# A change to a kernel

A Trainium2 kernel in Tile. Each change is traced through the code before it is run; then its result is given, and at the end why.

## The inputs

From the reference program:

~~~python
D_MODEL = 1024
BATCH = 1
SEQ = 256
DEPTH = 2
D_FF = 2816
DSA_HEADS = 4
DSA_HEAD_DIM = 128
IDX_HEADS = 8
IDX_DIM = 64
TOPK_MAX = 256
RWKV_HEADS = 8
RWKV_HEAD_DIM = 64
RWKV_WIDTH = RWKV_HEADS * RWKV_HEAD_DIM
DECAY_LORA = 64
AAA_LORA = 64
GATE_LORA = 128
RWKV_GN_EPS = 64e-5
DIFF_HEADS = 4
DIFF_QK_DIM = 64
DIFF_V_DIM = 2 * DIFF_QK_DIM
N_BRANCH = 3
BRANCH_WIDTH = 512
Q_BLOCK = 128
NORM_EPS = 1e-6
A_QKV = DSA_HEADS * DSA_HEAD_DIM
A_IQ = IDX_HEADS * IDX_DIM
DSA_SEGMENTS = (A_QKV, A_QKV, A_QKV, A_IQ, IDX_DIM, IDX_HEADS)
RWKV_SEGMENTS = (RWKV_WIDTH, RWKV_WIDTH, RWKV_WIDTH, DECAY_LORA, AAA_LORA, GATE_LORA)
DIFF_SEGMENTS = (DIFF_HEADS * 2 * DIFF_QK_DIM, DIFF_HEADS * 2 * DIFF_QK_DIM, DIFF_HEADS * DIFF_V_DIM)
GATE_COLS = N_BRANCH * D_MODEL
GROUP_SEGMENTS = (sum(DSA_SEGMENTS), sum(RWKV_SEGMENTS), sum(DIFF_SEGMENTS), GATE_COLS)
D_IN = sum(GROUP_SEGMENTS)
RWKV_STREAM = sum(RWKV_SEGMENTS)
kernel_name = 'hybrid_dsa_rwkv7_diffattn_block'
~~~

The reference program's inputs, by name, type and shape:

~~~text
x: float32 [1, 256, 1024]
ffn1_norm_pre: float32 [2, 1024]
ffn1_norm_post: float32 [2, 1024]
ffn1_w_gate: float32 [2, 1024, 2816]
ffn1_w_up: float32 [2, 1024, 2816]
ffn1_w_down: float32 [2, 2816, 1024]
mix_norm_pre: float32 [2, 1024]
mix_norm_post: float32 [2, 1024]
w_in: float32 [2, 1024, 8520]
rwkv_mu: float32 [2, 1792]
rwkv_w0: float32 [2, 512]
rwkv_w_up: float32 [2, 64, 512]
rwkv_a0: float32 [2, 512]
rwkv_a_up: float32 [2, 64, 512]
rwkv_g_up: float32 [2, 128, 512]
rwkv_k_k: float32 [2, 512]
rwkv_k_a: float32 [2, 512]
rwkv_r_k: float32 [2, 512]
rwkv_ln_w: float32 [2, 512]
rwkv_ln_b: float32 [2, 512]
diff_lambda_q1: float32 [2, 64]
diff_lambda_k1: float32 [2, 64]
diff_lambda_q2: float32 [2, 64]
diff_lambda_k2: float32 [2, 64]
diff_subln: float32 [2, 128]
w_branch: float32 [2, 3, 512, 1024]
w_out: float32 [2, 1024, 1024]
ffn2_norm_pre: float32 [2, 1024]
ffn2_norm_post: float32 [2, 1024]
ffn2_w_gate: float32 [2, 1024, 2816]
ffn2_w_up: float32 [2, 1024, 2816]
ffn2_w_down: float32 [2, 2816, 1024]
~~~

## The kernel

This version passes the check below. Parts that the changes do not touch are left out, as marked.

~~~python
import math
from contextlib import ExitStack, contextmanager
import numpy as np
import concourse.bass as bass
from concourse import mybir
F32 = mybir.dt.float32
F32R = mybir.dt.float32r
I32 = mybir.dt.int32
AF = mybir.ActivationFunctionType
OP = mybir.AluOpType
AX = mybir.AxisListType
D = 1024
T = 256
DEPTH = 2
FF = 2816
EPS = 1e-6
RING = 4
EXTRA = 7
WARM = 13, 6
LAG = 2
SHARE = 3
PLACE = {"ffn1": 8, "mix": 48, "ffn2": 8}
GN_EPS = 64e-5
CDEC = math.exp(-0.5)
C_Q, C_K, C_V, C_QI, C_KI = 0, 512, 1024, 1536, 2048
C_RW = 2120
C_DQ, C_DK, C_DV = 3912, 4424, 4936
C_G = 5448
NEG = -1.0e30
LOW = -3.0e38
USED = -3.4e38
class Block:
    def __init__(self, tc, ins, out, ctx):
        self.tc, self.nc, self.ins, self.out = tc, tc.nc, ins, out
        self.cst = self.pool(ctx, "cst")
        self.xp = self.pool(ctx, "xp")
        self.x = [None, None]
        self.hp = self.pool(ctx, "hp")
        self.rawp = self.pool(ctx, "rawp", 2)
        self.pool(ctx, "line").tile([128, 16], F32, name="line")
        self.ring = self.pool(ctx, "ring", RING)
        self.prm = self.pool(ctx, "prm")
        self.gbp = self.pool(ctx, "gbp", 2)
        self.junk = self.pool(ctx, "junk", 2)
        self.sq = self.pool(ctx, "sq", 1)
        self.st = self.pool(ctx, "st", 4)
        self.pool(ctx, "line2").tile([128, 8], F32, name="line")
        self.dr = self.pool(ctx, "dr", 2, space=bass.MemoryType.DRAM)
        self.acc = self.pool(ctx, "acc", 3, space=bass.MemoryType.PSUM)
        self.rwp = self.pool(ctx, "rwp", 3, space=bass.MemoryType.PSUM)
        self.atp = self.pool(ctx, "atp", 2, space=bass.MemoryType.PSUM)
        self.turn = self.splits = self.share = 0
        self.later, self.jobs = [], []
        self.last = self.tr = self.dma = self.after_load = self.small = None
        self.first = ()
        self.consts = self.constants()
        next(self.consts)
    def pool(self, ctx, name, bufs=1, **kw):
        if "space" not in kw:
            kw["reuse_waits"] = "tile"
        return ctx.enter_context(self.tc.tile_pool(name=name, bufs=bufs, **kw))
    def pn(self):
        return self.tc.high_priority(offset=6000000)
    def p0(self):
        return self.tc.high_priority(offset=4000000)
    def pe(self):
        return self.tc.high_priority(offset=3000000)
    def p1(self):
        return self.tc.high_priority(offset=2000000)
    @contextmanager
    def behind(self, *ins):
        with ExitStack() as c:
            for i in ins:
                if i is not None:
                    c.enter_context(self.tc.issue_after(i.ins))
            yield
    def bank(self, pool, name="ps"):
        return pool.tile([128, 512], F32, name=name, tag="b")
    def wide(self):
        self.turn += 1
        return self.bank((self.acc, self.rwp)[self.turn % 2])
    def constants(self):
        nc, c = self.nc, self.cst
        def t(shape, name, dt=F32):
            return c.tile(shape, dt, name=name)
        jz = self.gbp.tile([128, D], F32, name="jf", tag="gb")
        nc.vector.memset(jz[:, 128:384], 0.0)
        self.zero = jz[:, 128:384].bitcast(mybir.dt.bfloat16)
        jf = jz[:, :128]
        with self.pn():
            nc.gpsimd.iota(jf, pattern=[[1, 128]], base=0, channel_multiplier=-1, allow_small_or_imprecise_dtypes=True)
        def cmp(name, op):
            m = t([128, 128], name)
            nc.vector.tensor_scalar(m, jf, 0.0, None, op0=op)
            return m
        with self.pn():
            self.ident = cmp("ident", OP.is_equal)
        self.one = t([128, 1], "one")
        nc.vector.memset(self.one, 1.0)
        self.mhalf = t([128, 8], "mhalf")
        nc.vector.memset(self.mhalf, -0.5)
        yield
        self.mstrict = cmp("mstrict", OP.is_lt)
        self.mT = t([128, 2, 128], "mT")
        nc.vector.tensor_scalar(self.mT[:, 0, :], jf, 0.0, None, op0=OP.is_gt)
        nc.vector.tensor_scalar(self.mT[:, 1, :], jf, 0.0, None, op0=OP.is_ge)
        def blk(d, m):
            nc.gpsimd.memset(m, 1.0)
            v = m.rearrange("p (b c) -> p b c", c=d)
            nb = 128 // d
            nc.gpsimd.affine_select(out=v, in_=v, compare_op=OP.is_ge, fill=0.0, base=0,
                                    pattern=[[-d, nb], [0, d]], channel_multiplier=1)
            nc.gpsimd.affine_select(out=v, in_=v, compare_op=OP.is_ge, fill=0.0, base=d - 1,
                                    pattern=[[d, nb], [0, d]], channel_multiplier=-1)
            return m
        b64 = blk(64, t([128, 128], "blk64"))
        self.diag16 = blk(16, t([128, 128], "blk16"))
        self.bd = b64
        self.lev = [self.diag16, blk(32, t([128, 128], "blk32")), b64]
        self.even = t([128, 4, 2, 16], "even")
        nc.vector.memset(self.even, 0.0)
        d8 = self.diag16.rearrange("p (b x) -> p b x", x=16)
        nc.vector.tensor_add(self.even[:, :, 0, :], d8[:, 0:4], d8[:, 4:8])
        self.bones = t([128, 2], "bones")
        nc.vector.tensor_copy(self.bones, b64.rearrange("p (h c) -> p h c", c=64)[:, :, 0])
        self.id2 = t([64, 128], "id2")
        nc.vector.tensor_copy(self.id2[:, 0:64], self.ident[0:64, 0:64])
        nc.vector.tensor_copy(self.id2[:, 64:128], self.ident[0:64, 0:64])
        def causal(name, keep, fill):
            m = t([128, 256], name)
            nc.gpsimd.memset(m, keep)
            nc.gpsimd.affine_select(out=m[:, 128:256], in_=m[:, 128:256], compare_op=OP.is_ge, fill=fill, base=0,
                                    pattern=[[-1, 128]], channel_multiplier=1)
            return m
        self.cmS = causal("cmS", 0.0, LOW)
        t([128, 8], "line")
    def keep_warm(self, n):
        with self.pn(), self.behind(self.tr):
            ps = self.bank(self.acc)
            for _ in range(n):
                self.nc.tensor.matmul(ps, self.zero[:, :128], self.zero, start=True, stop=True)
    def tick(self):
        for job in list(self.jobs):
            with self.p1(), self.behind(self.last, self.small):
                if next(job, job) is job:
                    self.jobs.remove(job)
    def drain(self, *jobs):
        while any(j in self.jobs for j in jobs):
            self.tick()
    def start(self, job):
        self.jobs.append(job)
        return job
    def mm(self, *a, **k):
        self.small = self.nc.tensor.matmul(*a, **k)
    def tpose(self, *a, **k):
        self.small = self.nc.tensor.transpose(*a, **k)
    def load(self, src, k, n):
        raw = self.rawp.tile([128, 2048], F32, name="raw", tag="raw")
# ... lines 159 to 169 left out
    def split(self, src, k, n, pool=None):
        pool = pool or self.ring
        hi = pool.tile([128, 1024], F32R, name="wh", tag="wh")[:, :k * n].rearrange("p (k n) -> p k n", n=n)
        lo = pool.tile([128, 1024], F32R, name="wl", tag="wl")[:, :k * n].rearrange("p (k n) -> p k n", n=n)
        with self.p0(), self.behind(*(self.first if self.last is None else ())):
            self.splits += 1
            pair = self.split_to(hi, lo, src, self.nc.gpsimd if self.share and self.splits % self.share == 0 else None)
        if self.last is None:
            self.first = pair
        return hi, lo
    def split_to(self, hi, lo, src, engine=None):
        return self.nc.scalar.copy(hi, src), (engine or self.nc.vector).tensor_sub(lo, src, hi.bitcast(F32))
    def mm3(self, ps, xh, xl, wh, wl, first, last, weights_stationary):
        mm = self.nc.tensor.matmul
        if weights_stationary:
            mm(ps, wh, xl, start=first, stop=False)
            mm(ps, wh, xh, start=False, stop=False)
            self.last = mm(ps, wl, xh, start=False, stop=last)
        else:
            mm(ps, xl, wh, start=first, stop=False)
            mm(ps, xh, wh, start=False, stop=False)
            self.last = mm(ps, xh, wl, start=False, stop=last)
    def run_skew(self, steps, head=0, tail=0):
        n = len(steps)
        order = [(t, i) for t in range(2) for i in range(head)]
        order += [(t, i) for i in range(head, n - tail) for t in range(2)]
        order += [(t, i) for t in range(2) for i in range(n - tail, n)]
        held = {}
        for j, (t, i) in enumerate(order):
            if self.later and (head and j == head - 1 or tail and j == len(order) - 1):
                self.later.pop(0)()
            if t == 0:
                wait = RING <= i < head or i >= n - tail
                held[i] = steps[i][0](self.extra if wait else self.ring)
            steps[i][1](t, held[i])
            self.tick()
    def steps_b(self, rows, n, ksteps, xk, psum, done=None):
        per = max(1, min(1024 // n, ksteps))
        steps, ps, raws = [], {}, {}
        nb = (n + 511) // 512
        def mk(k0):
            def ld(pool):
                if k0 % (2 * per) == 0:
                    kk = min(2 * per, ksteps - k0)
                    raws[0] = self.load(rows(k0, kk), kk, n)
                o = k0 % (2 * per)
                return self.split(raws[0][:, o:o + per, :], per, n, pool)
            def go(t, w):
                if k0 == 0:
                    ps[t] = [psum() for _ in range(nb)]
                for kk in range(per):
                    xh, xl = xk(k0 + kk, t)
                    for b in range(nb):
                        c0, c1 = b * 512, min(n, b * 512 + 512)
                        self.mm3(ps[t][b][:, :c1 - c0], xh, xl, w[0][:, kk, c0:c1], w[1][:, kk, c0:c1],
                                 k0 + kk == 0, k0 + kk == ksteps - 1, False)
                if k0 + per == ksteps and done is not None:
                    done(t, ps[t])
            return ld, go
        for k0 in range(0, ksteps, per):
            steps.append(mk(k0))
        return steps
    def load_a(self, w, c0, n):
        return self.load(w[:, c0:c0 + n], 8, n)
    def gemm_a(self, raw, n, ps):
        for j in range((n + 127) // 128):
            m = min(128, n - j * 128)
            wh, wl = self.split(raw[:, :, j * 128:j * 128 + m], 8, m)
            for k in range(8):
                self.mm3(ps[:m, j * 256:(j + 1) * 256], self.hh[:, k, :], self.hl[:, k, :],
                         wh[:, k, :], wl[:, k, :], k == 0, k == 7, True)
                if k % 8 == 7:
                    self.tick()
# ... lines 243 to 256 left out
    def bcast(self, row, n, pool, tag, name):
        g = pool.tile([128, n], F32, name=name, tag=tag)
        with self.p0(), self.behind(self.dma):
            self.nc.sync.dma_start(g, bass.AP(tensor=row.tensor, offset=row.offset, ap=[[0, 128], [1, n]]))
        return g
    def rstd(self, parts, width):
        nc = self.nc
        ss = self.st.tile([128, 2], F32, name="ss")
        s = 1.0 / math.sqrt(width)
        for i, p in enumerate(parts):
            j = self.sq.tile([128, 512], mybir.dt.bfloat16, name="junk")
            nc.scalar.activation(j, p, AF.Square, scale=s, accum_out=ss[:, i:i + 1])
        r = self.st.tile([128, 1], F32, name="rstd")
        nc.vector.tensor_scalar(r, ss[:, 0:1], ss[:, 1:2], EPS, op0=OP.add, op1=OP.add)
        nc.gpsimd.tensor_tensor(r, r, self.mhalf[:, 0:1], op=OP.pow)
        return r
    def pre_norm(self, t):
# ... lines 274 to 283 left out
        with self.pn():
            xs = [self.x[t][:, h * 512:(h + 1) * 512] for h in range(2)]
            r = self.rstd(xs, D)
            for h in range(2):
                xn = self.junk.tile([128, 512], F32, name="xn")
                nc.vector.scalar_tensor_tensor(xn, xs[h], r, g[:, h * 512:(h + 1) * 512], op0=OP.mult, op1=OP.mult)
                xns.append(xn)
        def rest():
            with self.pn(), self.behind(self.last):
                for h in range(2):
                    ps = self.bank(self.atp).rearrange("p (k c) -> p k c", c=128)
                    for k in range(4):
                        self.tr = nc.tensor.transpose(ps[:, k, :], xns[h][:, k * 128:(k + 1) * 128], self.ident)
                    sl = (slice(None), slice(h * 4, h * 4 + 4), slice(t * 128, t * 128 + 128))
                    pair = self.split_to(self.hh[sl], self.hl[sl], ps)
                if self.last is None:
                    self.first = pair
# ... lines 301 to 304 left out
    def new_h(self):
        o = PLACE[self.phases[0][0]]
        self.h = self.hp.tile([128, 16 * T + 40], F32R, name="h")[:, o - 8:o - 8 + 16 * T].rearrange(
            "p (k a c) -> p k a c", k=8, a=2)
        self.hl, self.hh = self.h[:, :, 0, :], self.h[:, :, 1, :]
    def hx(self, k, t):
        s = slice(t * 128, t * 128 + 128)
        return self.hh[:, k, s], self.hl[:, k, s]
    def post_norm(self, t, ps, g, factor):
        nc = self.nc
        with self.pn():
            r = self.rstd(ps, D)
            for h in range(2):
                s = slice(h * 512, h * 512 + 512)
                y = self.junk.tile([128, 512], F32, name="xn")
                nc.vector.scalar_tensor_tensor(y, ps[h], r, g[:, s], op0=OP.mult, op1=OP.mult)
                nc.vector.scalar_tensor_tensor(self.x[t][:, s], y, factor, self.x[t][:, s], op0=OP.mult, op1=OP.add)
                if not self.phases:
                    nc.sync.dma_start(self.out[0, t * 128:t * 128 + 128, s], self.x[t][:, s])
        self.pre_norm(t)
    def ffn(self, l, p, ctx):
# ... lines 326 to 330 left out
        gh = [gp.tile([128, 2, T], F32R, name=f"gh{i}") for i in range(11)]
        gl = [gp.tile([128, 2, T], F32R, name=f"gl{i}") for i in range(11)]
        gate = {}
        def gate_done(t, ps):
            gate[t] = ps[0]
        def up_done(t, ps):
            with self.p1():
                a = self.junk.tile([128, 512], F32, name="xn")
                nc.scalar.activation(a, gate[t], AF.Silu)
                nc.vector.tensor_mul(a, a, ps[0])
                tr = self.bank(self.atp).rearrange("p (k c) -> p k c", c=128)
                for k in range(4):
                    nc.tensor.transpose(tr[:, k, :], a[:, k * 128:(k + 1) * 128], self.ident)
                for q in range(2):
                    s = slice(t * 128, t * 128 + 128)
                    self.split_to(gh[q][:, :, s], gl[q][:, :, s], tr[:, 2 * q:2 * q + 2, :])
        def rows(w):
            return lambda k0, k: w[k0 * 128:(k0 + k) * 128, 0:512]
        acc = self.wide
        self.run_skew(self.steps_b(rows(wg), 512, 8, self.hx, acc, gate_done)
                      + self.steps_b(rows(wu), 512, 8, self.hx, acc, up_done), head=8 if self.last is not None else 4)
        for b in range(2, 11):
            rg = self.load_a(wg, b * 256, 256)
            ru = self.load_a(wu, b * 256, 256)
            a, u = self.junk.tile([128, 512], F32, name="xn"), up.tile([128, 512], F32, name="un")
# ... lines 356 to 363 left out
        def gx(k, t):
            s = slice(t * 128, t * 128 + 128)
            return gh[k // 2][:, k % 2, s], gl[k // 2][:, k % 2, s]
        self.run_skew(self.steps_b(lambda k0, k: wd[k0 * 128:(k0 + k) * 128, :], D, 22, gx, acc,
                                   lambda t, ps: self.post_norm(t, ps, gpost, 0.5)), tail=EXTRA)
    def params(self, l):
        nc, ins, prm = self.nc, self.ins, self.prm
        rows = self.ep.tile([128, 512], F32, name="prow", tag="s")[:34, :128]
        r = 0
        with self.p0(), self.behind(self.dma):
# ... lines 374 to 376 left out
            self.wau = prm.tile([128, 512], F32, name="wau")
            nc.sync.dma_start(self.wau[0:64, :], ins["rwkv_w_up"][l])
            nc.sync.dma_start(self.wau[64:128, :], ins["rwkv_a_up"][l])
            self.gup = prm.tile([128, 512], F32, name="gup")
# ... lines 381 to 385 left out
        lq = self.ep.tile([128, 512], F32, name="lq", tag="s")[:, :256].rearrange("p (a c) -> p a c", c=64)
# ... lines 387 to 390 left out
        with self.p1():
            ps = self.bank(self.atp)
            nc.tensor.transpose(ps[:, :34], rows, self.ident[:34, :34])
            col = prm.tile([128, 34], F32, name="col")
# ... lines 395 to 397 left out
            self.omu = prm.tile([128, 14], F32, name="omu")
            nc.vector.tensor_scalar(self.omu, self.mu, -1.0, 1.0, op0=OP.mult, op1=OP.add)
            self.oka = prm.tile([128, 4], F32, name="oka")
            nc.vector.tensor_scalar(self.oka, self.k_a, -1.0, 1.0, op0=OP.mult, op1=OP.add)
            self.rkb = prm.tile([128, 4, 2], F32, name="rkb")
            nc.vector.tensor_tensor(self.rkb, self.bones[:, None, :].to_broadcast([128, 4, 2]),
                                    self.r_k[:, :, None].to_broadcast([128, 4, 2]), op=OP.mult)
            pr = self.ep.tile([128, 512], F32, name="lpr", tag="s")[:, :128].rearrange("p (a c) -> p a c", c=64)
            lv = lq.rearrange("p (a b) c -> p a b c", b=2)
            nc.vector.tensor_tensor(pr, lv[:, :, 0, :], lv[:, :, 1, :], op=OP.mult)
            e = prm.tile([128, 2], F32, name="lam2")
            nc.vector.tensor_reduce(e, pr, axis=AX.X, op=OP.add)
            self.lam2 = e
    def mixer(self, l, ctx):
# ... lines 412 to 415 left out
        for t in range(2):
            d = self.dr.tile([128, D], F32, name=f"xd{t}")
            nc.sync.dma_start(d, self.x[t])
            xd.append(d)
        acc = lambda: self.bank(self.acc)
        va, vd = (self.xp.tile([128, 2, 512], F32, name=n, tag=tag) for n, tag in (("va", "x0"), ("vd", "x1")))
        def rows(c0):
            return lambda k0, k: w[k0 * 128:(k0 + k) * 128, c0:c0 + 512]
        def keep(dst):
            def f(t, ps):
                with self.pe():
                    nc.scalar.copy(dst[:, t, :], ps[0])
            return f
        wb = ins["w_branch"][l]
        gates, mx, kept = {}, {}, {}
        def gate(n, t, h):
            if n != 1 and (n, h) != (0, 0):
                return self.ep.tile([128, 512], F32, name="g", tag="s")
            key, o = (n, t if n == 1 else 0), h if n == 1 else t
            if not o:
                kept[key] = (self.tp.tile([128, 1024], F32, name="g1", tag="qk", bufs=4) if n == 1 else
                             self.xp.tile([128, 1024], F32, name="g0", tag="x0"))
            return kept[key][:, o * 512:o * 512 + 512]
        def gate_steps(n, h, acc=acc):
            def gate_done(t, ps):
                with self.pe():
                    gates[n, t, h] = gate(n, t, h)
                    nc.scalar.copy(gates[n, t, h], ps[0])
            return self.steps_b(rows(C_G + n * D + h * 512), 512, 8, self.hx, acc, gate_done)
        self.ep = self.pool(ctx, "ep", 10, side="right")
# ... lines 446 to 453 left out
        self.tp = self.pool(c2, "tp", 2)
# ... lines 455 to 460 left out
        def cols(c0, tag):
            d = self.tp.tile([128, 4, T], F32, name=tag, tag="qk", bufs=4)
            for b in range(2):
                raw = self.load_a(w, c0 + b * 256, 256)
                ps = acc()
                self.gemm_a(raw, 256, ps)
                with self.pe():
                    nc.scalar.copy(d[:, 2 * b:2 * b + 2, :], ps.rearrange("p (j c) -> p j c", c=T))
            return d
        self.gp = None
        st = {}
        self.share = SHARE
        st["qi"] = cols(C_QI, "qi")
        raw = self.load_a(w, C_KI, 72)
        ps = acc()
        self.gemm_a(raw, 72, ps)
        with self.pe():
            st["kw"] = self.tp.tile([128, 512], F32, name="kw", tag="rl", bufs=1)[:72, :T]
# ... lines 479 to 482 left out
        st["k"] = cols(C_K, "k")
        self.run_skew(self.steps_b(rows(C_DV), 512, 8, self.hx, acc, keep(vd)))
        st["dq"] = cols(C_DQ, "dq")
        while "scored" not in st:
# ... lines 487 to 489 left out
        for n, h in ((1, 0), (1, 1), (0, 0), (0, 1), (2, 1)):
            self.run_skew(gate_steps(n, h))
        self.share = 0
        self.drain(rwkv)
        c1.__exit__(None, None, None)
        self.gp = self.pool(ctx, "gp", side="right")
        def pieces(y):
            return lambda k, t: tuple(p[k // 2][:, k % 2, t * 128:t * 128 + 128] for p in y)
        yb = self.new_y(self.gp)
        with self.p1():
            for i in range(2):
                self.split_to(yb[0][i], yb[1][i], st["yb"][:, 2 * i:2 * i + 2, :])
        def proj_steps(n, y, prev=None, last=False, acc=acc):
            def proj_done(h):
                def f(t, ps):
                    with self.p1():
                        g = gates[n, t, h]
                        nc.vector.tensor_mul(g, g, ps[0])
                        if prev is not None:
                            nc.vector.tensor_add(g, g, gates[prev, t, h])
                        if last:
                            tr = self.bank(self.atp).rearrange("p (k c) -> p k c", c=128)
                            for k in range(4):
                                nc.tensor.transpose(tr[:, k, :], g[:, k * 128:(k + 1) * 128], self.ident)
                            mx[t, h] = [self.ep.tile([128, 4, 128], F32R, name=n, tag="s") for n in ("mh", "ml")]
                            self.split_to(*mx[t, h], tr)
                return f
            out = []
            for h in range(2):
                src = lambda k0, k, h=h: wb[n, k0 * 128:(k0 + k) * 128, h * 512:h * 512 + 512]
                out += self.steps_b(src, 512, 4, pieces(y), acc, proj_done(h))
            return out
        self.drain(dsa, diff)
        with self.p1(), self.behind(self.exp):
            for g in gates.values():
                nc.scalar.activation(g, g, AF.Sigmoid)
        self.run_skew(proj_steps(1, yb))
        self.run_skew(proj_steps(0, st["ya"], prev=1))
        for t in range(2):
            self.x[t] = self.xp.tile([128, D], F32, name=f"xr{t}", tag=f"x{t}")
            nc.sync.dma_start(self.x[t], xd[t])
        gpost = self.bcast(ins["mix_norm_post"][l], D, self.gbp, "gb", "gpost")
        c2.__exit__(None, None, None)
        self.extra = self.pool(ctx, "extra", EXTRA)
        steps = proj_steps(2, st["yc"], prev=0, last=True, acc=self.wide)
        wo = ins["w_out"][l]
        steps += self.steps_b(lambda k0, k: wo[k0 * 128:(k0 + k) * 128, :], D, 8,
                              lambda k, t: tuple(p[:, k % 4, :] for p in mx[t, k // 4]), self.wide,
                              lambda t, ps: self.post_norm(t, ps, gpost, 1.0))
        self.run_skew(steps, tail=EXTRA)
    def new_y(self, pool):
        return [[pool.tile([128, 2, T], F32R, name=n, tag="y", bufs=8 if pool is self.gp else 4) for _ in range(2)]
                for n in ("yh", "yl")]
    def softmax(self, lm, n, S, name):
        nc = self.nc
        nm = self.st.tile([128, 4], F32, name="nm" + name)
        sm = self.st.tile([128, 4], F32, name="sm" + name)
        nc.vector.tensor_reduce(nm[:, :n], lm, axis=AX.X, op=OP.max, negate=True)
        for i in range(n):
            self.exp = nc.scalar.activation(lm[:, i, :], lm[:, i, :], AF.Exp, bias=nm[:, i:i + 1], accum_out=sm[:, i:i + 1])
        nc.vector.reciprocal(sm[:, :n], sm[:, :n])
        return sm
    def dsa(self, st, va):
        nc = self.nc
        qi, kw = st["qi"], st["kw"]
        ki = self.tp.tile([128, T], F32, name="ki", bufs=1)
        ps = self.bank(self.atp)
        self.mm(ps[:, :T], self.id2, kw[0:64, :], start=True, stop=True)
        nc.scalar.copy(ki, ps[:, :T])
        wi = self.tp.tile([128, 2, 8], F32, name="wi", bufs=1)
        ps = self.bank(self.atp)
# ... lines 561 to 564 left out
        for t in range(2):
            S = 128 * (t + 1)
            o = 256 - S
            ts = slice(t * 128, t * 128 + 128)
            sc = self.tp.tile([128, S], F32, name="sc", tag="sc", bufs=2)
            for g in range(2):
# ... lines 571 to 576 left out
                for b, ps in enumerate(pss):
                    rl = self.tp.tile([128, 512], F32, name="rl", tag="rl", bufs=1)[:, :2 * S].rearrange("p (j s) -> p j s", s=S)
# ... lines 579 to 584 left out
            for _ in range(8):
                m8 = self.st.tile([128, 8], F32, name="m8")
# ... lines 587 to 595 left out
        pt0 = self.tp.tile([128, 4, T], F32, name="pt0", tag="pt0", bufs=1)
        pt1 = self.tp.tile([128, 4, 128], F32, name="pt1", tag="pt1", bufs=1)
        for t in range(2):
            S = 128 * (t + 1)
            ts = slice(t * 128, t * 128 + 128)
            lm = self.tp.tile([128, 1024], F32, name="lm", tag="lm", bufs=1)[:, :4 * S].rearrange("p (j s) -> p j s", s=S)
            for h2 in range(2):
                yield
                ps = self.bank(self.atp)[:, :2 * S].rearrange("p (j s) -> p j s", s=S)
                for j in range(2):
                    self.mm(ps[:, j, :], q[:, 2 * h2 + j, ts], k[:, 2 * h2 + j, :S], start=True, stop=True)
                nc.vector.scalar_tensor_tensor(lm[:, 2 * h2:2 * h2 + 2, :], ps, 128 ** -0.5,
                                               sel[t][:, None, :].to_broadcast([128, 2, S]), op0=OP.mult, op1=OP.add)
            rs = self.softmax(lm, 4, S, "a")
            for h in range(4):
                nc.scalar.mul(lm[:, h, :], lm[:, h, :], rs[:, h:h + 1])
            for _ in range(LAG + t):
                yield
            for s in range(t + 1):
                yield
                ps = self.bank(self.atp).rearrange("p (h c) -> p h c", c=128)
                for h in range(4):
                    self.tpose(ps[:, h, :], lm[:, h, s * 128:s * 128 + 128], self.ident)
                nc.scalar.copy(pt0[:, :, ts] if s == 0 else pt1, ps)
        y = st["ya"] = self.new_y(self.y2)
        for h2 in range(2):
            yield
            ps = self.bank(self.atp).rearrange("p (j c) -> p j c", c=T)
            for j in range(2):
                h = 2 * h2 + j
                hs = slice(h * 128, h * 128 + 128)
                self.mm(ps[:, j, :], va[:, 0, hs], pt0[:, h, :], start=True, stop=False)
                self.mm(ps[:, j, 128:], va[:, 1, hs], pt1[:, h, :], start=False, stop=True)
            self.split_to(y[0][h2], y[1][h2], ps)
        st["attended"] = True
    def diff(self, st, vd):
        nc = self.nc
        while "attended" not in st:
            yield
        q, k = st["dq"], st["dk"]
        e = self.lam2
        with self.behind(self.exp):
            nc.scalar.activation(e, e, AF.Exp)
        yts = []
        lam = self.prm.tile([128, 1], F32, name="lam")
        nc.vector.tensor_scalar(lam, e[:, 0:1], e[:, 1:2], self.li, op0=OP.subtract, op1=OP.add)
        for t in range(2):
            S = 128 * (t + 1)
            o = 256 - S
            ts = slice(t * 128, t * 128 + 128)
            pt0 = self.tp.tile([128, 4, 128], F32, name="dpt0", tag="pt0", bufs=1)
            pt1 = self.tp.tile([128, 4, 128], F32, name="dpt1", tag="pt1", bufs=1) if t else None
            for h2 in range(2):
                lm = self.tp.tile([128, 1024], F32, name="lm", tag="lm", bufs=1)[:, :4 * S].rearrange(
# ... lines 650 to 652 left out
                for j in range(2):
                    for mp in range(2):
                        rw = slice(mp * 64, mp * 64 + 64)
                        self.mm(pss[mp][:, j, :], q[rw, 2 * h2 + j, ts], k[rw, 2 * h2 + j, :S], start=True, stop=True)
                for mp, ps in enumerate(pss):
                    nc.vector.scalar_tensor_tensor(lm[:, 2 * mp:2 * mp + 2, :], ps, 0.125,
                                                   self.cmS[:, None, o:].to_broadcast([128, 2, S]),
                                                   op0=OP.mult, op1=OP.add)
                rs = self.softmax(lm, 4, S, "d")
                for j in range(2):
                    p0, p1 = lm[:, j, :], lm[:, 2 + j, :]
                    nc.vector.tensor_scalar(p1, p1, rs[:, 2 + j:3 + j], lam, op0=OP.mult, op1=OP.mult)
                    nc.vector.scalar_tensor_tensor(p0, p0, rs[:, j:j + 1], p1, op0=OP.mult, op1=OP.subtract)
# ... lines 666 to 680 left out
            ss = self.st.tile([128, 4], F32, name="dss")
            for h in range(4):
                j = self.sq.tile([128, 512], mybir.dt.bfloat16, name="junk")
# ... lines 684 to 686 left out
            yt = self.junk.tile([128, 512], F32, name="yt", tag="xn").rearrange("p (h c) -> p h c", c=128)
# ... lines 688 to 691 left out
        for _ in range(2 * LAG):
# ... lines 693 to 704 left out
    def rwkv_in(self, w, l, st):
        nc = self.nc
        def shifted(dst, m0):
            raw = self.load_a(w, C_RW + m0 * 128, 256)
            ps = self.bank(self.acc)
            self.gemm_a(raw, 256, ps)
            with self.pe():
                for j in range(2):
                    z, p = dst[j], ps[:, j * T:(j + 1) * T]
                    nc.scalar.mul(z, p, self.omu[:, m0 + j:m0 + j + 1])
                    nc.vector.scalar_tensor_tensor(z[:, 1:T], p[:, 0:T - 1], self.mu[:, m0 + j:m0 + j + 1], z[:, 1:T],
                                                   op0=OP.mult, op1=OP.add)
        wa = self.rs.tile([128, T], F32, name="wa", bufs=1)
        sg = self.rs.tile([128, T], F32, name="sg", bufs=1)
        shifted([wa, sg], 12)
        strip = self.rs.tile([128, 16, 16], F32, name="strip", tag="q", bufs=8)
        halves = [dict(hf=hf, sg=sg) for hf in range(2)]
        self.start(self.rwkv_lora(halves, wa, sg))
        for hf, h in enumerate(halves):
            for n, m0 in (("k", 4), ("v", 8), ("r", 0)):
                d = self.ep.tile([128, 2, T], F32, name=n, tag="s")
# ... lines 726 to 729 left out
        def job():
            yield from self.rwkv_pre(halves[1], strip)
            while "ready" not in halves[0]:
                yield
            Z = yield from self.rwkv_solve(list(zip(halves[0]["up"], halves[1]["up"])), strip)
            yield from self.rwkv(halves, Z, l, st)
        return self.start(job())
    def rwkv_lora(self, halves, wa, sg):
        nc = self.nc
        nc.scalar.activation(wa[0:64, :], wa[0:64, :], AF.Tanh)
        nc.scalar.activation(sg, sg, AF.Sigmoid)
        for hf, h in enumerate(halves):
            yield
            if hf:
                pair = self.yp.tile([128, 4, T], F32, name="lora", tag="yb")
                h["sw"], h["a"] = pair[:, 0:2, :], pair[:, 2:4, :]
            else:
                for n in ("sw", "a"):
                    h[n] = self.ep.tile([128, 2, T], F32, name=n, tag="s")
            pss = [self.bank(self.rwp).rearrange("p (j c) -> p j c", c=T) for _ in range(2)]
            for j in range(2):
                pr = 2 * hf + j
                for ps, rows in zip(pss, (slice(0, 64), slice(64, 128))):
                    self.mm(ps[:, j, :], self.wau[rows, pr * 128:pr * 128 + 128], wa[rows, :],
                                     start=True, stop=True)
            for dst, ps, bias in ((h["sw"], pss[0], self.w0), (h["a"], pss[1], self.a0)):
                for j in range(2):
                    nc.scalar.activation(dst[:, j, :], ps[:, j, :], AF.Sigmoid, bias=bias[:, 2 * hf + j:2 * hf + j + 1])
    def rwkv_pre(self, h, strip):
        nc = self.nc
        hf, r, k, v, sw, a = (h[n] for n in ("hf", "r", "k", "v", "sw", "a"))
        E = lambda name: self.ep.tile([128, 2, T], F32, name=name, tag="s")
        vt = h["vt"] = self.rs.tile([128, 2, 256], F32, name="vt", bufs=2)
        ps = self.bank(self.rwp).rearrange("p (c j x) -> p c j x", c=2, j=2)
        for c in range(2):
            for j in range(2):
                self.tpose(ps[:, c, j, :], v[:, j, c * 128:c * 128 + 128], self.ident)
        nc.scalar.copy(vt, ps.rearrange("p c j x -> p c (j x)"))
        kk = E("kk")
        for j in range(2):
            nc.scalar.mul(kk[:, j, :], k[:, j, :], self.k_k[:, 2 * hf + j:2 * hf + j + 1])
        sq = E("sq")
        nc.scalar.activation(sq, kk, AF.Square)
        for _ in range(LAG):
            yield
        nb = self.bank(self.rwp)
        for c in range(2):
            for j in range(2):
                self.mm(nb[:, c * 4 + j * 2:c * 4 + j * 2 + 2], sq[:, j, c * 128:c * 128 + 128], self.bones,
                                 start=True, stop=True)
        rn = self.st.tile([128, 8], F32, name="rn")
        nc.vector.tensor_scalar_max(rn, nb[:, :8], 1e-24)
        nc.gpsimd.tensor_tensor(rn, rn, self.mhalf, op=OP.pow)
        rnb = [self.rs.tile([128, 256], F32, name="rnb", tag="q", bufs=8) for _ in range(2)]
        for c in range(2):
            nc.gpsimd.tensor_copy(rnb[c].rearrange("p (h x) -> p h x", x=64),
                                  rn[:, c * 4:c * 4 + 4, None].to_broadcast([128, 4, 64]))
        kp = E("kp")
        for j in range(2):
            i = 2 * hf + j
            nc.vector.tensor_scalar(kp[:, j, :], a[:, j, :], self.k_a[:, i:i + 1], self.oka[:, i:i + 1],
                                    op0=OP.mult, op1=OP.add)
        nc.vector.tensor_mul(kp, kp, k)
        rk = E("rk")
        nc.vector.tensor_mul(rk, r, kp)
        for _ in range(2 * LAG):
            yield
        nb = self.bank(self.rwp)
        for c in range(2):
            for j in range(2):
                self.mm(nb[:, c * 4 + j * 2:c * 4 + j * 2 + 2], rk[:, j, c * 128:c * 128 + 128],
                                 self.rkb[:, 2 * hf + j, :], start=True, stop=True)
        bn = h["bn"] = self.rs.tile([128, 8], F32, name="bn", bufs=2)
        nc.vector.tensor_copy(bn, nb[:, :8])
        cs = E("cs")
        for j in range(2):
            for c in range(2):
                s = slice(c * 128, c * 128 + 128)
                nc.vector.tensor_tensor_scan(cs[:, j, s], self.one.to_broadcast([128, 128]), sw[:, j, s], 0.0,
                                             op0=OP.mult, op1=OP.add)
        cm = self.rs.tile([128, 4], F32, name="cm", bufs=2)
        c4 = cs.rearrange("p j (c x) -> p (j c) x", x=128)
        nc.vector.tensor_copy(cm, c4[:, :, 63])
        nc.vector.tensor_tensor(c4, c4, cm[:, :, None].to_broadcast([128, 4, 128]), op=OP.subtract)
        nc.vector.tensor_sub(sw, cs, sw)
        sp = h["sp"] = self.rs.tile([128, 2], F32, name="sp", bufs=2)
        cmv = cm.rearrange("p (j c) -> p j c", c=2)
        dsum = self.rs.tile([128, 2], F32, name="dsum", bufs=2)
        nc.vector.tensor_add(dsum, cs[:, :, 127], cmv[:, :, 1])
        yield
        ps = self.bank(self.rwp).rearrange("p (j c) -> p j c", c=T)
        for j in range(2):
            for c in range(2):
                self.tpose(ps[:, j, c * 128:c * 128 + 128], rnb[c][:, j * 128:j * 128 + 128], self.ident)
        nc.vector.tensor_mul(kk, kk, ps)
        nc.vector.tensor_mul(a, a, kk)
        nc.scalar.activation(sp, dsum, AF.Exp, scale=-CDEC)
        e2 = E("e2")
        nc.scalar.activation(e2, cs, AF.Exp, scale=CDEC)
        nc.scalar.activation(sw, sw, AF.Exp, scale=-CDEC)
        nc.scalar.activation(cs, cs, AF.Exp, scale=-CDEC)
        bk = self.gbp.tile([128, 2, 2, T], F32, name=f"bk{hf}", tag="gb")
        beta, kappa = h["beta"], h["kappa"] = bk[:, 0], bk[:, 1]
        nc.vector.tensor_mul(beta, a, e2)
        ar = h["ar"] = [self.arp.tile([128, 2, 2, 128], F32, name=f"ar{c}", tag="s") for c in range(2)]
        for c in range(2):
            s = slice(c * 128, c * 128 + 128)
            nc.vector.scalar_tensor_tensor(ar[c][:, :, 0, :], kk[:, :, s], -1.0, sw[:, :, s], op0=OP.mult, op1=OP.mult)
        for _ in range(2 * LAG):
            yield
        h["up"] = [self.lp.tile([128, 4, 128], F32, name=f"up{i}", tag="s") for i in range(3)]
        yield
        pss = [self.bank(self.rwp).rearrange("p (u x) -> p u x", x=128) for _ in range(2)]
        for u in range(4):
            c, j = u // 2, u % 2
            for b in range(2):
                rw = slice(b * 64, b * 64 + 64)
                self.mm(pss[b][:, u, :], ar[c][rw, j, 0, :], beta[rw, j, c * 128:c * 128 + 128], start=True, stop=True)
        for b, ps in enumerate(pss):
            if b:
                yield
            L = self.lp.tile([128, 4, 128], F32, name="L", tag="s")
            nc.vector.tensor_tensor(L, ps, self.mstrict[:, None, :].to_broadcast([128, 4, 128]), op=OP.mult)
            tmp = self.lp.tile([128, 4, 128], F32, name="tmp", tag="s")
            nc.vector.tensor_tensor(tmp, L, self.diag16[:, None, :].to_broadcast([128, 4, 128]), op=OP.mult)
            q = 2 * hf + b
            nc.vector.tensor_reduce(strip[:, 4 * q:4 * q + 4, :], tmp.rearrange("p u (g x) -> p u x g", x=16),
                                    axis=AX.X, op=OP.add)
# ... lines 858 to 862 left out
        for c in range(2):
            s = slice(c * 128, c * 128 + 128)
            nc.vector.tensor_tensor(ar[c][:, :, 1, :], r[:, :, s], cs[:, :, s], op=OP.mult)
        h["ready"] = True
    def rwkv_solve(self, Ls, strip):
        nc = self.nc
        S = lambda name: self.rs.tile([128, 16, 16], F32, name=name, tag="q", bufs=8)
        d1 = self.dr.tile([16, 128, 16], F32, name="d1")
# ... lines 871 to 875 left out
        for i in range(1, 16):
            p = pr[:, :i, :i]
            nc.vector.tensor_tensor(p, X[:, :i, :i].rearrange("p j c -> p c j"),
                                    lb[:, i:i + 1, :i].to_broadcast([128, i, i]), op=OP.mult)
            nc.vector.tensor_reduce(X[:, i, :i], p, axis=AX.X, op=OP.add)
            if i % 2 == 0:
                    yield
        nc.vector.tensor_copy(XT, X.rearrange("p i c -> p c i"))
        d2 = self.dr.tile([16, 128, 16], F32, name="d2")
        nc.sync.dma_start(d2.rearrange("u (b i) c -> (u b) i c", i=16), XT)
        zs = S("zs")
        nc.sync.dma_start(zs, d2.rearrange("u t c -> t u c"))
        d3 = self.dr.tile([1024, 16], F32, name="d3")
        nc.sync.dma_start(d3.rearrange("(b i) c -> b i c", i=16), X[0:128:2])
        xs = self.rs.tile([128, 8, 16], F32, name="xs", tag="q", bufs=8)
        nc.sync.dma_start(xs, d3.rearrange("(v p) c -> p v c", p=128))
        d16 = self.diag16.rearrange("p (b x) -> p b x", x=16)[:, None, :, :].to_broadcast([128, 4, 8, 16])
        even = self.even.rearrange("p b h x -> p (b h) x")[:, None].to_broadcast([128, 4, 8, 16])
        Zs, Ts = [], []
        yield
        for q in range(4):
            Zs.append(self.ep.tile([128, 4, 128], F32, name="Z", tag="s"))
            nc.vector.tensor_tensor(Zs[q].rearrange("p u (g x) -> p u g x", x=16),
                                    zs[:, 4 * q:4 * q + 4, None, :].to_broadcast([128, 4, 8, 16]), d16, op=OP.mult)
            if q < 2:
                Ts.append(self.ep.tile([128, 4, 128], F32, name="T", tag="s"))
                nc.gpsimd.tensor_tensor(Ts[q].rearrange("p v (g x) -> p v g x", x=16),
                                        xs[:, 4 * q:4 * q + 4, None, :].to_broadcast([128, 4, 8, 16]), even, op=OP.mult)
            yield
        for i, mask in enumerate(self.lev):
# ... lines 906 to 909 left out
            for g in range(2):
                yield
                if i:
                    zc = self.ep.tile([128, 4, 128], F32, name="zc", tag="s")
                    for e in range(2):
                        nc.scalar.copy(flat(zc, e), half(Zs[2 * g + e], 0))
                    ps = self.bank(self.rwp).rearrange("p (v x) -> p v x", x=128)
                    for n in range(4):
# ... lines 918 to 920 left out
                for n in range(4):
                    u = 2 * (n % 2)
                    self.mm(ps[:, n, :], Ls[i][g][:, n, :], half(Zs[2 * g + n // 2][:, u:u + 2], 1),
                                     start=True, stop=True)
                W = self.lp.tile([128, 4, 128], F32, name="W", tag="s")
                nc.vector.tensor_tensor(W, ps, mask[:, None].to_broadcast([128, 4, 128]), op=OP.mult)
                Ws.append(W)
            for g in range(2):
                yield
                m = 64 if i == 2 else 128
                ps = self.bank(self.rwp).rearrange("p (v x) -> p v x", x=128)
                for n in range(4):
                    self.mm(ps[:, n, :], Ts[g][:, n, :], Ws[g][:, n, :], start=True, stop=True)
                for e in range(2):
                    z = half(Zs[2 * g + e][:m], 1)
                    nc.vector.tensor_add(z, z, flat(ps[:m], e))
        return Zs
    def rwkv(self, halves, Z, l, st):
        nc = self.nc
        L4 = lambda name: self.lp.tile([128, 512], F32, name=name, tag="s")
        Q = lambda name: self.rs.tile([128, 256], F32, name=name, tag="q", bufs=8)
        psb = lambda: self.bank(self.rwp)
        for hf, h in enumerate(halves):
# ... lines 944 to 966 left out
        for c in range(2):
# ... lines 968 to 1015 left out
            for hf, h in enumerate(halves):
# ... lines 1017 to 1029 left out
                mean = self.st.tile([128, 4], F32, name="mean")
# ... lines 1031 to 1036 left out
                var = self.st.tile([128, 4], F32, name="var")
# ... lines 1038 to 1050 left out
        for _ in range(2 * LAG):
            yield
        y = st["yb"] = self.yp.tile([128, 4, T], F32, name="yb", tag="yb")
        for hf, h in enumerate(halves):
# ... lines 1055 to 1060 left out
def hybrid_block(tc, ins, out, phases=None):
    nc = tc.nc
    with ExitStack() as ctx:
# ... lines 1064 to 1067 left out
        def load_x(t):
            b.x[t] = b.xp.tile([128, D], F32, name=f"x{t}", tag=f"x{t}")
            with b.p0():
                nc.sync.dma_start(b.x[t], x[t * 128:t * 128 + 128, :])
        def second():
            with b.behind(*b.first):
                b.pre_norm(1)
            b.later.pop()()
# ... lines 1076 to 1079 left out
        b.after_load = lambda: load_x(1)
# ... lines 1081 to 1087 left out
_INS = ["x", "ffn1_norm_pre", "ffn1_norm_post", "ffn1_w_gate", "ffn1_w_up", "ffn1_w_down", "mix_norm_pre",
# ... lines 1089 to 1092 left out
_OUTS = [((1, T, D), "float32")]
def kernel(**inputs):
# ... lines 1095 to 1101 left out
    for name in _INS:
        a = _np.ascontiguousarray(inputs[name])
        arrays[f"in_{name}_dram"] = a
        args[name] = nc.dram_tensor(f"in_{name}_dram", a.shape, _mybir.dt.from_np(a.dtype), kind="ExternalInput").ap()
    outs = []
    for i, (shape, dtype) in enumerate(_OUTS):
        dt = _mybir.dt.from_np(_np.dtype(dtype))
        outs.append(nc.dram_tensor(f"out_{i}_dram", shape, dt, kind="ExternalOutput").ap())
# ... lines 1110 to 1114 left out
~~~

## The check

Each version is built for the chip and then run in the instruction-level simulator with its race detector on. The run must end, and the outputs must be finite and agree with the reference within bounds. A version can fail by a data race, a semaphore race, a deadlock, NaN or inf, wrong values, a read of memory that it has not written, or a refusal by the build. The simulator fills memory that was never written with NaN and refuses most reads of bytes that still belong to an earlier tile. Tile gives a tile its slot at its first write; tiles of one tag take their slots in the order in which the code first writes them, while other ready work may be reordered; a deadlock over slots is found when the kernel is built.

## Change 1, to the kernel above

~~~diff
--- before.py
+++ after.py
@@ -51,7 +51,7 @@
         self.atp = self.pool(ctx, "atp", 2, space=bass.MemoryType.PSUM)
         self.turn = self.splits = self.share = 0
         self.later, self.jobs = [], []
-        self.last = self.tr = self.dma = self.after_load = self.small = None
+        self.last = self.tr = self.dma = self.after_load = self.small = self.attended = None
         self.first = ()
         self.consts = self.constants()
         next(self.consts)
@@ -499,14 +499,15 @@
         with self.p1():
             for i in range(2):
                 self.split_to(yb[0][i], yb[1][i], st["yb"][:, 2 * i:2 * i + 2, :])
-        def proj_steps(n, y, prev=None, last=False, acc=acc):
+        def proj_steps(n, y, prev=None, keep=False, last=False, acc=acc):
             def proj_done(h):
                 def f(t, ps):
                     with self.p1():
                         g = gates[n, t, h]
                         nc.vector.tensor_mul(g, g, ps[0])
                         if prev is not None:
-                            nc.vector.tensor_add(g, g, gates[prev, t, h])
+                            p = gates[prev, t, h]
+                            nc.vector.tensor_add(p if keep else g, g, p)
                         if last:
                             tr = self.bank(self.atp).rearrange("p (k c) -> p k c", c=128)
                             for k in range(4):
@@ -519,12 +520,14 @@
                 src = lambda k0, k, h=h: wb[n, k0 * 128:(k0 + k) * 128, h * 512:h * 512 + 512]
                 out += self.steps_b(src, 512, 4, pieces(y), acc, proj_done(h))
             return out
+        with self.p1(), self.behind(self.exp):
+            for n in range(3):
+                for (m, _, _), g in gates.items():
+                    if m == n:
+                        nc.scalar.activation(g, g, AF.Sigmoid)
+        self.run_skew(proj_steps(0, st["ya"]))
+        self.run_skew(proj_steps(1, yb, prev=0, keep=True))
         self.drain(dsa, diff)
-        with self.p1(), self.behind(self.exp):
-            for g in gates.values():
-                nc.scalar.activation(g, g, AF.Sigmoid)
-        self.run_skew(proj_steps(1, yb))
-        self.run_skew(proj_steps(0, st["ya"], prev=1))
         for t in range(2):
             self.x[t] = self.xp.tile([128, D], F32, name=f"xr{t}", tag=f"x{t}")
             nc.sync.dma_start(self.x[t], xd[t])
@@ -626,7 +629,7 @@
                 hs = slice(h * 128, h * 128 + 128)
                 self.mm(ps[:, j, :], va[:, 0, hs], pt0[:, h, :], start=True, stop=False)
                 self.mm(ps[:, j, 128:], va[:, 1, hs], pt1[:, h, :], start=False, stop=True)
-            self.split_to(y[0][h2], y[1][h2], ps)
+            self.attended = self.split_to(y[0][h2], y[1][h2], ps)[1]
         st["attended"] = True
     def diff(self, st, vd):
         nc = self.nc
@@ -765,11 +768,10 @@
             for j in range(2):
                 self.tpose(ps[:, c, j, :], v[:, j, c * 128:c * 128 + 128], self.ident)
         nc.scalar.copy(vt, ps.rearrange("p c j x -> p c (j x)"))
-        kk = E("kk")
+        kk, sq = E("kk"), E("sq")
+        kks = [self.k_k[:, 2 * hf + j:2 * hf + j + 1] for j in range(2)]
         for j in range(2):
-            nc.scalar.mul(kk[:, j, :], k[:, j, :], self.k_k[:, 2 * hf + j:2 * hf + j + 1])
-        sq = E("sq")
-        nc.scalar.activation(sq, kk, AF.Square)
+            nc.scalar.activation(sq[:, j, :], k[:, j, :], AF.Square, scale=kks[j])
         for _ in range(LAG):
             yield
         nb = self.bank(self.rwp)
@@ -821,7 +823,8 @@
         for j in range(2):
             for c in range(2):
                 self.tpose(ps[:, j, c * 128:c * 128 + 128], rnb[c][:, j * 128:j * 128 + 128], self.ident)
-        nc.vector.tensor_mul(kk, kk, ps)
+        for j in range(2):
+            nc.vector.scalar_tensor_tensor(kk[:, j, :], k[:, j, :], kks[j], ps[:, j, :], op0=OP.mult, op1=OP.mult)
         nc.vector.tensor_mul(a, a, kk)
         nc.scalar.activation(sp, dsum, AF.Exp, scale=-CDEC)
         e2 = E("e2")
@@ -895,8 +898,9 @@
         yield
         for q in range(4):
             Zs.append(self.ep.tile([128, 4, 128], F32, name="Z", tag="s"))
-            nc.vector.tensor_tensor(Zs[q].rearrange("p u (g x) -> p u g x", x=16),
-                                    zs[:, 4 * q:4 * q + 4, None, :].to_broadcast([128, 4, 8, 16]), d16, op=OP.mult)
+            with self.behind(self.attended):
+                nc.vector.tensor_tensor(Zs[q].rearrange("p u (g x) -> p u g x", x=16),
+                                        zs[:, 4 * q:4 * q + 4, None, :].to_broadcast([128, 4, 8, 16]), d16, op=OP.mult)
             if q < 2:
                 Ts.append(self.ep.tile([128, 4, 128], F32, name="T", tag="s"))
                 nc.gpsimd.tensor_tensor(Ts[q].rearrange("p v (g x) -> p v g x", x=16),
~~~

### Trace

1. The diff, in order.
   - `__init__` adds `self.attended = None`.
   - `proj_steps` gains `keep`; the add's output becomes `p if keep else g`.
   - The Sigmoid loop and two `run_skew(proj_steps(...))` calls move ahead of `self.drain(dsa, diff)`. Branch 0 now runs first, then branch 1 with `prev=0, keep=True`. Buffers: gate tiles in `ep` tag "s", `tp` tag "qk", `xp` tag "x0"; PSUM pool `acc`.
   - `dsa` records the `tensor_sub` of its last split in `self.attended`.
   - `rwkv_pre`: `sq` is computed from `k` with a scale pointer; `kk` is first written later, from `k` and PSUM. Tag "s" of `ep`.
   - `rwkv_solve`: the four `Zs` products are issued behind `self.attended`.

2. Is the arithmetic of the three branches unchanged? Before, branch 1 gave g1 = s1·p1, branch 0 gave g0 = s0·p0 + g1, and branch 2 gave g2 = s2·p2 + g0. Now branch 0 has `prev=None`, so g0 = s0·p0. Branch 1 computes g1 = s1·p1, then `nc.vector.tensor_add(p if keep else g, g, p)` with p = `gates[0, t, h]`, so g0 = s1·p1 + s0·p0. Branch 2 still passes `prev=0` and adds that sum. First trip (t=0, h=0), middle (t=1, h=0) and last (t=1, h=1) all use the same key (n, t, h). Input and output coincide exactly in the in-place add, and the same holds for `tensor_mul(g, g, ps[0])`. Only the order of the two operands of one fp32 add differs.

3. Do the sigmoids still cover every gate once? The new double loop takes n = 0, 1, 2 and matches the first key component. All `gates[n, t, h]` are filled in `gate_done` during the earlier gate runs. The run order for (2, 0) sits on left-out lines, but the old loop likewise iterated over the dict before any projection, and no later gate run is printed. Each gate gets one Sigmoid, traced before its multiply.

4. Is `st["ya"]` present when `proj_steps(0, st["ya"])` is built, now that the drain follows? `per` is 1024 // 512 = 2, so a gate run has 4 steps × 2 halves = 8 ticks. The five printed gate runs come after `while "scored" not in st`, giving 40 ticks, plus those of `drain(rwkv)`. From the attention loop on, `dsa` yields 2 + LAG(2) + 1 = 5 at t=0, 2 + 3 + 2 = 7 at t=1, and 2 for the output: 14. Both `st["ya"]` and "attended" are therefore set, and all four y tiles written in trace order, before the projection reads them. Lines before that loop are left out; no printed wait in `dsa` holds it longer.

5. `st["yc"]` might be needed before `diff` ends. It is read only in `proj_steps(2, st["yc"], ...)`, below the drain. Closed.

6. Which storage could the moved work lose, with `diff` still live? Gates of branch 1 lie in `tp` tag "qk", whose pool ends at `c2.__exit__`; their last read is now in branch 1's projection, above that exit. `diff` also uses `tp`, and its drain is above the exit too. `xr1` takes tag "x1" from `vd`, read by `diff`; its `tile()` and DMA still come after the drain. `xr0` takes tag "x0" from `g0`, which branch 2 reads after that DMA in the trace; this DMA can be held while other ready work passes it. The new write to `g0` in branch 1 is earlier than branch 2's read, so it adds no later holder. The projections rotate `acc`; the printed parts of `diff` and `dsa` take `atp`. The new interleaving gives no waiting cycle between the banks.

7. `self.behind(self.exp)` now uses whichever Exp is latest when the block is traced. It is an earlier Scalar instruction, so Sigmoids following it likely form no cycle. The Trainium skill, on ScalarE activation LUTs, says a load is placed before any activation that needs a different set, so a change of set costs time and not values.

8. `sq` in `rwkv_pre`: before, `kk = k·k_k` and `sq = kk²`. Now `activation(sq[:, j, :], k[:, j, :], AF.Square, scale=kks[j])` gives (k·k_k)². `kks[j]` is a [128, 1] column of `self.k_k`, in SBUF, indexed 2·hf + j: 0, 1 for half 0 and 2, 3 for half 1. The same page states func(scale·in + bias) with a per-partition scale pointer. Both j halves of `sq` are written before the `bones` matmuls. Equal.

9. `kk`: who writes it before `tensor_mul(a, a, kk)`? The two new `scalar_tensor_tensor` calls write j = 0 and j = 1, each [128, 256], as (k·k_k)·ps. `kk` has no reader in between: `kp` uses `k`, `rk` uses `r` and `kp`. Only `ps` is in PSUM, so the one-PSUM-input limit holds. The result equals the old product.

10. Does the changed first-write order in `ep` (10 slots) exhaust it? Old order: kk, sq, kp, rk, cs, e2. New: sq, kp, rk, cs, kk, e2. For half 0 the old peak at `e2`, counting printed tiles, is r, sw, a of half 0, k, v, r of half 1, kk, kp, cs, e2 = 10 (v of half 0 and rk being free). New, at `cs`: k in place of kk, the same count. At the `kk` write: k, r, sw, a, three of half 1, kp, cs, kk = 10; k is then released by that write, and `e2` makes 10 again. No yield separates `kk` from `e2`, so no other job's allocation falls between. At `sq` and `kp` one tile fewer is held. Half 1 keeps sw and a in `yp`, so the same exchange holds there. The peak does not rise.

11. Can `Zs` behind `self.attended` hang? At first it may be None, which `behind` skips. Otherwise it is a Vector `tensor_sub` (`split_to(...)[1]` with no engine argument), and the `Zs` product is also on Vector. The referenced instruction is always traced earlier, even one left from layer 0. Its inputs are `va`, `pt0`, `pt1` and an `atp` bank, none produced by `Zs`, and its y slots are in `y2`. The edge runs backward only. The gpsimd `Ts` is outside the block and reads `xs`, not `Zs`.

12. Operands and names: `keep` shadows the outer function only inside `proj_steps`; the remaining call passes `prev`, `last`, `acc` by name. Closed.

13. Weighing: no certain fault was met. The riskiest new access is branch 0 and 1's projection before the drain, closed by `y = st["ya"] = self.new_y(self.y2)` being reached within 14 of 40 ticks. Next is the later first write of `kk`, closed by k's release before `e2`. The forecast is a pass, with residual doubt in slot order on left-out lines.

Verdict before the run: it passes the check (chance of passing: 82 in 100).

### Result

The version deadlocked.

~~~text
DeadlockException: Deadlock detected!
Tile sq_2815 (needed by I-2816, InstActivation from kernel.py::774) is waiting for a slot of tag 's' of pool 'ep' (bufs=10); all of that tag's slots are held by a_2341, cs_2795, g_1871, g_1924, k_2223, k_2535, kp_2654, r_2471, r_2692, sw_2340.
Tile xr1_4767 (needed by I-4768, InstDMACopy from kernel.py::533) is waiting for a slot of tag 'x1' of pool 'xp' (bufs=1); all of that tag's slots are held by vd_1759.
Tile g1_3763 (needed by I-3764, InstTensorCopy from kernel.py::443) is waiting for a slot of tag 'qk' of pool 'tp' (bufs=4); all of that tag's slots are held by dk_3453, dq_3310, k_2944, q_2756.
Tile ps_3829 (needed by I-3830, InstMatmult from kernel.py::189) is waiting for a slot of tag 'b' of pool 'acc' (bufs=3); all of that tag's slots are held by ps_3625, ps_3639, ps_3811.
Tile wh_4064 (needed by I-4066, InstTensorCopy from kernel.py::181) is waiting for a slot of tag 'wh' (without tag= or offset=, a tile's tag is its name) of pool 'ring' (bufs=4); all of that tag's slots are held by wh_3807, wh_3867, wh_3937, wh_3971.
Tile raw_4232 (needed by I-4233, InstDMACopy from kernel.py::164) is waiting for a slot of tag 'raw' (without tag= or offset=, a tile's tag is its name) of pool 'rawp' (bufs=2); all of that tag's slots are held by raw_4062, raw_4140.
If the tiles on a line above must be live at the same time, raise bufs= for their tag or give some of them another tag.
  line 1114, in kernel: with _tile.TileContext(nc) as tc:
~~~

## Trying a fix

The first line names the root: `sq_2815` of half 1 waits in `ep` for ten tiles: two `g`, both `k` and `r`, and `a`, `sw`, `kp`, `cs` of half 0. Half 0 yields after `dsum`; half 1's `sq` is then written before half 0's `kk`. The changed `kk` lines defer `kk`'s first write past that yield. So `kk` queues behind `sq_2815`, yet only `kk` frees `k_2223`, and `ar`, which reads `kk`, must free `sw_2340`. Step 10 overlooked half 1 between `cs` and `kk`. Formerly `kk` already held its slot, `k` was gone, and `ar` could free `kk` and `sw`. The other five lines are likely consequences. A repair must give `kk` storage without a new slot. `k` has no printed use afterwards, so its tile can take `kk`, keeping the new `sq`.

~~~diff
--- before.py
+++ after.py
@@ -769,5 +769,5 @@
                 self.tpose(ps[:, c, j, :], v[:, j, c * 128:c * 128 + 128], self.ident)
         nc.scalar.copy(vt, ps.rearrange("p c j x -> p c (j x)"))
-        kk, sq = E("kk"), E("sq")
+        kk, sq = k, E("sq")
         kks = [self.k_k[:, 2 * hf + j:2 * hf + j + 1] for j in range(2)]
         for j in range(2):
~~~

`kk` no longer asks for a slot: the product overwrites `k` in place, after `sq` and `kp` have read it. `ar` can then release `k` and `sw` of half 0, which admits `sq_2815` and later `e2`. Per half, occupancy never exceeds the old kernel's. A left-out later read of `k` would get wrong values, but the old ten-slot count leaves no room for one. A second fault among the moved projections or the `Zs` ordering remains possible; a pass is likelier. Chance of passing: 84 in 100.

The patched version passed the check.

The pass confirms that the deadlock is gone and that the outputs stay within bounds; the patched version was not run on a chip. The patch cures the fault: the new `sq` and the fused product stay, and only the separate `kk` tile is given up, so `k`'s slot is kept until `ar` has read the product. That no left-out line reads `k` later was inferred from the old slot count; the pass bears it out. The line that starts half 0's `rwkv_pre` is left out; that it runs as a job beside half 1's is read from the wait for `"ready"` in `job` and from the holders in the message. The queue behind `sq_2815` is not the whole fault: even ahead of it, by the holders in the message, `kk` would find the same ten slots held, and `k` is not free before `kk` is written. Storage without a new slot is not the only possible repair, either: the message also offers a larger `bufs=`.

## Why change 1 failed

The deciding rule stands in the check's text: tiles of one tag are first written in code order. When all slots of a tag are held, at least one must therefore be releasable without the tile that waits or any tile that comes later in that tag.

Before the change, `kk` had its slot before the `yield` and `k` ended at `tensor_mul(kp, kp, k)`. Half 0 could go on to `ar[c][:, :, 0, :]` without another "s" tile of `ep`.

On a chip. The build stops while the instructions are being ordered, so no program exists and nothing reaches a chip.

The trace in hindsight. Step 10 went wrong. Its "No yield separates `kk` from `e2`" is true, but the `yield` between `dsum` and the `rnb` transposes separates `cs` from the moved `kk`, and half 1's `sq` comes in there. The step compared peak counts and treated k's release by the `kk` write as available, without asking whether that write could get its slot.

Its census also omitted the gates. `gate` puts (2, 0) in `ep` tag "s", the printed five gate runs omit (2, 0), and the last projection needs it. The count was "r, sw, a of half 0, k, v, r of half 1, kk, kp, cs, e2"; the message shows two `g` tiles and no half-1 `v`. With the two `g` added and that `v` taken off, the ten that the step counts at the `kk` write are eleven, for ten slots. The old count at `e2` becomes eleven too, but there `ar` could free `kk` and `sw` first, so equal peaks proved nothing.

Step 13 inherited this: it ranked the late `kk` second and closed it "by k's release before `e2`". Interleaving the two generators over `tick` and listing the ten holders would have shown the cycle.

To carry over. When a tile's first write, or another tile's last read, moves later, list the next first writes of that tag in code order, over all jobs that share it. For each one that finds the tag full, check that some slot can be released without that tile or a later one of the tag.
